# A change to a kernel

A Trainium2 kernel in raw Bass. Each change is traced through the code before it is run; then its result is given, and at the end why.

## The inputs

From the reference program:

~~~python
D_MODEL = 1024
BATCH = 1
SEQ = 256
DEPTH = 2
HEAD_DIM = 64
N_HEADS = D_MODEL // HEAD_DIM
N_HEADS_DIL = (3 * N_HEADS) // 4
N_HEADS_FOX = N_HEADS - N_HEADS_DIL
D_DIL = N_HEADS_DIL * HEAD_DIM
D_FOX = N_HEADS_FOX * HEAD_DIM
D_MIX = D_DIL + D_FOX
D_PROJ = 3 * D_DIL + 3 * D_FOX + N_HEADS_FOX
DILATED_PATTERNS = ((128, 1), (512, 4), (2048, 16))
BLOCK = 128
ROPE_THETA = 10000.0
N_EXPERTS = 16
N_GROUPS = 4
EXPERTS_PER_GROUP = N_EXPERTS // N_GROUPS
TOP_K = 2
D_FF_EXPERT = D_MODEL
DEEPNORM_ALPHA = (2.0 * DEPTH) ** 0.25
DEEPNORM_BETA = (8.0 * DEPTH) ** -0.25
LN_EPS = 1e-5
RMS_EPS = 1e-6
kernel_name = 'hymba_longnet_fox_grouped_moe_deepnorm'
_drawn_inputs = setup_inputs
def setup_inputs(seed: int = 0) -> dict:
    key = jax.random.key(seed)
    ks = jax.random.split(key, 16)
    f32 = jnp.float32
    def nrm(k, shape, scale):
        return jax.random.normal(k, shape, f32) * scale
    x = jax.random.normal(ks[0], (BATCH, SEQ, D_MODEL), f32)
    col_scale = jnp.concatenate([
        jnp.ones((2 * D_DIL,), f32), jnp.full((D_DIL,), DEEPNORM_BETA, f32),
        jnp.ones((2 * D_FOX,), f32), jnp.full((D_FOX,), DEEPNORM_BETA, f32),
        jnp.ones((N_HEADS_FOX,), f32)])
    w_in = nrm(ks[1], (DEPTH, D_MODEL, D_PROJ), D_MODEL ** -0.5) * col_scale
    b_forget = 3.0 + nrm(ks[2], (DEPTH, N_HEADS_FOX), 0.5)
    g_dil = 1.0 + nrm(ks[3], (DEPTH, D_DIL), 0.02)
    g_fox = 1.0 + nrm(ks[4], (DEPTH, D_FOX), 0.02)
    w_out = nrm(ks[5], (DEPTH, D_MIX, D_MODEL), D_MIX ** -0.5 * DEEPNORM_BETA)
    ln1_g = 1.0 + nrm(ks[6], (DEPTH, D_MODEL), 0.02)
    ln1_b = nrm(ks[7], (DEPTH, D_MODEL), 0.02)
    w_router = nrm(ks[8], (D_MODEL, N_EXPERTS), D_MODEL ** -0.5)
    b_router = nrm(ks[9], (N_EXPERTS,), 0.01)
    w_gate = nrm(ks[10], (DEPTH, N_EXPERTS, D_MODEL, D_FF_EXPERT), D_MODEL ** -0.5)
    w_up = nrm(ks[11], (DEPTH, N_EXPERTS, D_MODEL, D_FF_EXPERT), D_MODEL ** -0.5)
    w_down = nrm(ks[12], (DEPTH, N_EXPERTS, D_FF_EXPERT, D_MODEL), D_FF_EXPERT ** -0.5 * DEEPNORM_BETA)
    ln2_g = 1.0 + nrm(ks[13], (DEPTH, D_MODEL), 0.02)
    ln2_b = nrm(ks[14], (DEPTH, D_MODEL), 0.02)
    return {'x': x, 'w_in': w_in, 'b_forget': b_forget, 'g_dil': g_dil, 'g_fox': g_fox,
            'w_out': w_out, 'ln1_g': ln1_g, 'ln1_b': ln1_b, 'w_router': w_router,
            'b_router': b_router, 'w_gate': w_gate, 'w_up': w_up, 'w_down': w_down,
            'ln2_g': ln2_g, 'ln2_b': ln2_b}
def setup_inputs(seed=0):
    import zlib
    import numpy as np
    out = dict(_drawn_inputs(seed))
    spreads = {}
    factors = {'g_fox': 3.08, 'g_dil': 3.034}
    for name, (base, spread) in spreads.items():
        noise = np.random.default_rng([zlib.crc32(name.encode()), seed]).standard_normal(out[name].shape)
        drawn = base * np.exp(spread * noise) if base else spread * noise
        out[name] = __import__('jax').numpy.asarray(drawn.astype(out[name].dtype))
    for name, factor in factors.items():
        out[name] = (out[name] * factor).astype(out[name].dtype)
    return out
~~~

## The kernel

This version passes the check below. Parts that the changes do not touch are left out, as marked.

~~~python
from contextlib import ExitStack
import numpy as np
import concourse.bass as bass
from concourse import mybir
ALU = mybir.AluOpType
ACT = mybir.ActivationFunctionType
AX = mybir.AxisListType
F32 = mybir.dt.float32
I32 = mybir.dt.int32
P = 128
DEPTH, SEQ, D = 2, 256, 1024
HD = 64
N_DIL, N_FOX = 12, 4
HEADS = N_DIL + N_FOX
PAIRS = HEADS // 2
D_DIL, D_FOX = N_DIL * HD, N_FOX * HD
Q_DIL, K_DIL, V_DIL = 0, D_DIL, 2 * D_DIL
Q_FOX = 3 * D_DIL
K_FOX, V_FOX = Q_FOX + D_FOX, Q_FOX + 2 * D_FOX
ZF = V_FOX + D_FOX
TB = SEQ // P
KB = D // P
CH = 512
PAIRS_DIL = N_DIL // 2
UNITS = 2 * TB
QK_SLOT = (2, 3, 4, 6, 8, 9, 10, 11)
V_SLOT = ((0, 1), (5, 7))
NEXP, NGRP, EPG = 16, 4, 4
W = 64
T = 32
MOST = NEXP + (2 * SEQ - 1) // (P + 1)
ITEMS = MOST + 1
SLOTS = 16
AT_ONCE = 2
EVEN, UP, DOWN, ODD = 0, 4, 8, 12
TURNS = NEXP + 1
GATE_TURNS = NEXP // 2 + 1
ALPHA = (2.0 * DEPTH) ** 0.25
LN_EPS, RMS_EPS = 1e-5, 1e-6
INV_SCALE = 8.0
NEG = -1e30
SKEYS = P + SEQ
C_ID, C_AID = 0, P
C_TRI0 = 2 * P
C_MDIL = C_TRI0 + SEQ
C_MFOX = C_MDIL + SKEYS
C_COS = C_MFOX + SKEYS
C_SIN = C_COS + SEQ
C_ROT = C_SIN + SEQ
C_IOTA = C_ROT + P
C_PLACES = C_IOTA + SEQ
C_UP = C_PLACES + 4 * P
C_LO = C_UP + 8 * 16
C_L16 = C_LO + 8 * 16
C_ODD = C_L16 + NEXP * NEXP
C_END = C_ODD + NEXP
def constants():
# ... lines 58 to 68 left out
        at = b * P
# ... lines 70 to 84 left out
    t[:, C_UP:C_UP + 128] = np.tile((i4[None] > i4[:, None]).astype(np.float32).ravel(), 8)
    t[:, C_LO:C_LO + 128] = np.tile((i4[None] < i4[:, None]).astype(np.float32).ravel(), 8)
# ... lines 87 to 90 left out
def pair_cols(p):
    if p < PAIRS_DIL:
        return Q_DIL + p * P, K_DIL + p * P
    return Q_FOX + (p - PAIRS_DIL) * P, K_FOX + (p - PAIRS_DIL) * P
def slots_of(w, blocks):
    *lead, rows, cols = w.shape
    w = w.reshape(*lead, rows // (blocks * P), blocks, P, cols)
    return np.ascontiguousarray(np.moveaxis(w, -2, -3)).reshape(*lead, rows // (blocks * P), P, blocks * cols)
# ... lines 99 to 122 left out
def build(nc, x, w_in, w_out, w_gate, w_up, w_down, small, router, ln, consts, out):
    with ExitStack() as ctx:
        def sb(name, shape, dt=F32):
            return ctx.enter_context(nc.sbuf_tensor(name, shape, dt))
        def sem(name):
            return ctx.enter_context(nc.semaphore(name))
# ... lines 129 to 163 left out
        wr_sum = sb("wr_sum", [P, 2, NEXP])
        wr_tot = sb("wr_tot", [P, 2, NEXP])
        sel = sb("sel", [P, TB, NEXP])
        rank_tab = sb("rank_tab", [P, TB, NEXP])
        gate_tab = sb("gate_tab", [P, TB, NEXP])
        nsub = sb("nsub", [P, 2, NEXP])
        wide_shift = sb("wide_shift", [P, 1])
        wide = sb("wide", [P, NEXP + 1])
        kind_step = sb("kind_step", [P, 2, NEXP])
        itab = sb("itab", [P, 4, ITEMS])
        startf = sb("startf", [P, DEPTH + 1])
        start_i = sb("start_i", [P, DEPTH + 1], I32)
        n_i = sb("n_i", [P, DEPTH], I32)
        expert_i = sb("expert_i", [P, DEPTH * ITEMS], I32)
        kind_i = sb("kind_i", [P, DEPTH * ITEMS], I32)
        odd_i = sb("odd_i", [P, NEXP], I32)
        last_i = sb("last_i", [P, DEPTH * ITEMS], I32)
        v_tok = work[:, 0:2048].rearrange("p (t c) -> p t c", t=TB)
        raw = work[:, 0:2048].rearrange("p (t c) -> p t c", t=TB)
        oT = work[:, 2048:4096].rearrange("p (k s) -> p k s", k=KB)
        qk_raw = work[:, 4096:5120].rearrange("p (b s) -> p b s", b=2)
        turned_sin = work[:, 5120:5632]
        sq = work[:, 5632:6144].rearrange("p (b s) -> p b s", b=2)
        cum_by_head = work[0:N_FOX, 2048:3072].rearrange("p (f s) -> p f s", f=N_FOX)
        zflat = work[:]
        xg = zflat[:, 0:1024].rearrange("p (k s) -> p k s", k=KB)
        silu = zflat[:, 1024:2048]
        act = zflat[:, 2048:3072]
        act_t = zflat[:, 3072:4096]
# ... lines 193 to 196 left out
        lo = ctx.enter_context(nc.psum_tensor("lo", [P, 4, 512], F32))
        acc = ctx.enter_context(nc.psum_tensor("acc", [P, 4, 512], F32))
# ... lines 199 to 202 left out
        tri0 = cst[:, C_TRI0:C_TRI0 + SEQ]
        ones = cst[:, C_TRI0 + P:C_TRI0 + 2 * P]
# ... lines 205 to 212 left out
        h_ready = sem("h_ready")
# ... lines 214 to 253 left out
        sel_ready = sem("sel_ready")
        ranks_done = sem("ranks_done")
        counts_done = sem("counts_done")
        plan_ready = sem("plan_ready")
        dve_step = sem("dve_step")
        place_ready, gathered, xg_ready = sem("place_ready"), sem("gathered"), sem("xg_ready")
# ... lines 260 to 263 left out
        passed = sem("passed")
# ... lines 265 to 269 left out
        CONST_LOADS = 2
        SMALL = 16
        block = ctx.enter_context(nc.Block())
        @block.sync
        def _(sp):
            for s in range(SLOTS):
                sp.sem_inc(ring_free[s], 1)
            sp.sem_inc(proj_done, 1)
            def load_small(layer):
                sp.dma_start(params[:], small[bass.ds(layer, 1)].rearrange("l p n -> p (l n)")).then_inc(small_full, 16)
            sp.dma_start(cst[:, C_ID:C_ID + P], consts[:, C_ID:C_ID + P]).then_inc(ident_full, 16)
            sp.dma_start(h[:], x_v).then_inc(x_full, 16)
            def load_matrix(layer, m, expert, first, turn):
                for i in range(4 // AT_ONCE):
                    s = first + i * AT_ONCE
                    for free in ring_free[s:s + AT_ONCE]:
                        sp.wait_ge(free, turn)
                    src = expert_v[m][:, bass.ds(layer, 1), bass.ds(expert, 1), i, :]
                    sp.dma_start(ring[:, s:s + AT_ONCE, :].rearrange("p s n -> p (s n)"),
                                 src.rearrange("p l e f -> p (l e f)")).then_inc(ring_full[s], 16)
            with sp.Fori(0, DEPTH) as l:
                turn = sp.snap(l * TURNS + 1)
                gate_turn = sp.snap(l * GATE_TURNS + 1)
                for s in range(ODD):
                    if s == 2:
                        sp.wait_ge(proj_done, 2 * l + 1)
                        load_small(l)
                    if s == 4:
                        sp.sem_inc(passed, 1)
                        with sp.If(l < 1):
                            sp.dma_start(cst[:, P:C_END], consts[:, P:C_END]).then_inc(const_full, 16)
                            sp.dma_start(rparams[:], router).then_inc(const_full, 16)
                        sp.sem_inc(passed, 1)
                    sp.wait_ge(ring_free[s], gate_turn if s < UP else turn)
                    src = w_in_v[:, bass.ds(l, 1), s, :]
                    sp.dma_start(ring[:, s, :], src.rearrange("p l n -> p (l n)")).then_inc(ring_full[s], 16)
                for q in range(4):
                    sp.wait_ge(ring_free[ODD + q], gate_turn)
                    src = w_out_v[:, bass.ds(l, 1), q, :]
                    sp.dma_start(ring[:, ODD + q, :], src.rearrange("p l n -> p (l n)")).then_inc(ring_full[ODD + q], 16)
                load_matrix(l, 0, 0, EVEN, sp.snap(gate_turn + 1))
                load_matrix(l, 1, 0, UP, sp.snap(turn + 1))
                load_matrix(l, 2, 0, DOWN, sp.snap(turn + 1))
                load_matrix(l, 0, 1, ODD, sp.snap(gate_turn + 1))
                with sp.Fori(0, NEXP // 2 - 1) as j:
                    for i, first in ((1, EVEN), (2, ODD)):
                        load_matrix(l, 0, sp.snap(2 * j + i + 1), first, sp.snap(gate_turn + j + 2))
                        load_matrix(l, 1, sp.snap(2 * j + i), UP, sp.snap(turn + 2 * j + i + 1))
                        load_matrix(l, 2, sp.snap(2 * j + i), DOWN, sp.snap(turn + 2 * j + i + 1))
                load_matrix(l, 1, NEXP - 1, UP, sp.snap(turn + NEXP))
                load_matrix(l, 2, NEXP - 1, DOWN, sp.snap(turn + NEXP))
            sp.wait_ge(h_ready, 2 + 4 * DEPTH)
            sp.dma_start(out_v, h[:]).then_inc(out_full, 16)
            sp.wait_ge(out_full, 16)
        @block.gpsimd
        def _(pool):
            def load_norm(layer, which):
                for i in range(2):
                    v = ln[bass.ds(layer, 1), 2 * which + i]
                    pool.dma_start(ln_gb[:, i, :], v.rearrange("l d -> (l d)").partition_broadcast(P)).then_inc(ln_full, 16)
            with pool.Fori(0, DEPTH) as l:
                pool.wait_ge(h_ready, 4 * l + 2)
                pool.sem_inc(passed, 1)
                load_norm(l, 0)
                pool.wait_ge(h_ready, 4 * l + 4)
                pool.sem_inc(passed, 1)
                load_norm(l, 1)
        @block.tensor
        def _(pe):
            def turn_block(src, t, release=None):
                for b in range(2):
# ... lines 341 to 346 left out
                    mm.then_inc(turned, 1)
            def seed(t):
                for half in range(2):
                    nc.tensor.matmul(acc[:, 2 * t + half, :], alpha_ident, h[:, t, half * 512:(half + 1) * 512],
                                     start=True, stop=False, skip_group_check=True)
            def full_of(s, fulls):
                return fulls[2] if s % AT_ONCE else fulls[UP <= s < ODD]
# ... lines 354 to 385 left out
            def rotate(l, p, release):
# ... lines 387 to 393 left out
                nc.tensor.matmul(acc[:, 2, SEQ:2 * SEQ], rotate_by, qk_raw[:, p % 2, SEQ:2 * SEQ], start=False,
                                 stop=True, skip_group_check=True).then_inc(rot_done, 1)
            def scores(l, p):
                if p < PAIRS_DIL:
# ... lines 398 to 434 left out
            def sum_squares(g):
# ... lines 436 to 439 left out
                mm.then_inc(ssq_done, 1)
            def mix(l, t, ks, banks, first, last, fulls):
                for k in ks:
                    if t == 0 and k % 2 == 0:
                        pe.wait_ge(ring_full[ODD + k // 2], full_of(ODD + k // 2, fulls))
                    pe.wait_ge(o_copied, PAIRS * l + k + 1)
                    for half in range(2):
# ... lines 447 to 449 left out
                    if t == 1 and k in (1, 3):
                        mm.then_inc(ring_free[ODD + k // 2], 1)
                return mm
            def gather(ks, release=None):
                for k in ks:
                    for t in range(TB):
                        mm = nc.tensor.matmul(lo[:, 2 + k // 4, (k % 4) * P:(k % 4 + 1) * P],
                                              h[:, t, k * P:(k + 1) * P], place_t[:, t],
                                              start=(k % 4 == 0 and t == 0), stop=(t == 1), skip_group_check=True)
                        if release is not None and k == ks[0] and t == 0:
                            mm.then_inc(release, 1)
                    if k % 4 == 3:
                        mm.then_inc(gathered, 1)
# ... lines 463 to 468 left out
            def turn_gates():
                for t in range(TB):
                    mm = nc.tensor.transpose(lo[:, 3, t * P:(t + 1) * P], place_tg[:, t], ident)
                mm.then_inc(placeT_done, 1)
            def quarter(at, bank, lhsT, s, col, start, stop):
                return nc.tensor.matmul(lo[at * T:(at + 1) * T, bank, :], lhsT, ring[:, s, col:col + 512],
                                        start=start, stop=stop, skip_group_check=True)
            def tiny_gate_up(first, gate_full, full):
                for i in range(4):
                    if i % AT_ONCE == 0:
                        pe.wait_ge(ring_full[first + i], gate_full)
                        pe.wait_ge(ring_full[UP + i], full)
                    for kk in range(2):
                        k = 2 * i + kk
                        x_k, col, ends = xg[:, k, 0:T], kk * D, (k == 0, k == KB - 1)
                        quarter(2, 0, x_k, first + i, col, *ends)
                        gate = quarter(3, 0, x_k, first + i, col + 512, *ends)
                        up0 = quarter(0, 0, x_k, UP + i, col, *ends)
                        up1 = quarter(1, 0, x_k, UP + i, col + 512, *ends)
                    if i < 3:
                        gate.then_inc(ring_free[first + i], 1)
                        up1.then_inc(ring_free[UP + i], 1)
                    else:
                        gate.then_inc(gate_done, 1)
                        up0.then_inc(ring_free[first + 3], 1)
                        up1.then_inc(up_done, 1)
            def tiny_item(full, g, turn):
                pe.wait_ge(place_ready, turn + 1)
                gather(range(3), ring_free[UP + 3])
                pe.wait_ge(act_ready, g + 1)
                turn_gates()
                for b in range(4):
                    mm = nc.tensor.transpose(lo[:, 1, b * W:(b + 1) * W], act[0:W, b * P:(b + 1) * P], ident[0:W, 0:W])
                mm.then_inc(act_turned, 1)
                gather(range(3, 4))
                pe.wait_ge(act_t_ready, g + 1)
                for s in range(4):
                    if s % AT_ONCE == 0:
                        pe.wait_ge(ring_full[DOWN + s], full)
                    for half in range(2):
                        for kk in range(2):
                            f = 2 * s + kk
                            at = (f % 4) * W + (f // 4) * T
                            mm = quarter(2 * half + kk, 0, act_t[:, at:at + T], DOWN + s, kk * D + half * 512,
                                         s == 0, s == 3)
                    mm.then_inc(down_done if s == 3 else ring_free[DOWN + s], 1)
                pe.wait_ge(placeT_ready, g + 1)
                gather(range(4, KB), ring_free[DOWN + 3])
                scatter_halves(g)
            def scatter_halves(g):
# ... lines 519 to 524 left out
                mm.then_inc(scattered, 1)
            def narrow_gate(first, gate_full, full):
                for i in range(4):
                    if i % AT_ONCE == 0:
                        pe.wait_ge(ring_full[first + i], gate_full)
                    for kk in range(2):
                        k = 2 * i + kk
                        mm = halves(0, xg[:, k, 0:W], first + i, kk, k == 0, k == KB - 1)
                    mm.then_inc(gate_done if i == 3 else ring_free[first + i], 1)
                pe.wait_ge(ring_full[UP], full)
                halves(1, xg[:, 0, 0:W], UP, 0, True, False).then_inc(ring_free[first + 3], 1)
            def narrow_item(full, g, turn):
                for i in range(4):
                    if i >= 1 and i % AT_ONCE == 0:
                        pe.wait_ge(ring_full[UP + i], full)
                    for k in range(max(2 * i, 1), 2 * i + 2):
                        mm = halves(1, xg[:, k, 0:W], UP + i, k % 2, False, k == KB - 1)
                    mm.then_inc(up_done if i == 3 else ring_free[UP + i], 1)
                pe.wait_ge(place_ready, turn + 1)
                gather(range(3), ring_free[UP + 3])
                pe.wait_ge(act_ready, g + 1)
                for b in range(4):
                    mm = nc.tensor.transpose(lo[:, 1, b * P:(b + 1) * P], act[:, b * P:(b + 1) * P], ident)
                mm.then_inc(act_turned, 1)
                turn_gates()
                gather(range(3, 4))
                pe.wait_ge(act_t_ready, g + 1)
                for s in range(4):
                    if s % AT_ONCE == 0:
                        pe.wait_ge(ring_full[DOWN + s], full)
                    for kk in range(2):
                        f = 2 * s + kk
                        at = (f % 4) * P + (f // 4) * W
                        mm = halves(0, act_t[:, at:at + W], DOWN + s, kk, f == 0, f == KB - 1)
                    mm.then_inc(down_done if s == 3 else ring_free[DOWN + s], 1)
                pe.wait_ge(placeT_ready, g + 1)
                gather(range(4, KB), ring_free[DOWN + 3])
                scatter_halves(g)
            def wide_product(bank, lhsT, s, kk, start, stop):
# ... lines 564 to 567 left out
                return mm
            def wide_gate(last, first, gate_full, full):
                for i in range(4):
                    if i % AT_ONCE == 0:
                        pe.wait_ge(ring_full[first + i], gate_full)
                    for kk in range(2):
                        k = 2 * i + kk
                        mm = wide_product(0, xg[:, k, :], first + i, kk, k == 0, k == KB - 1)
                    if i == 3:
                        mm.then_inc(gate_done, 1)
                    elif last:
                        mm.then_inc(ring_free[first + i], 1)
                pe.wait_ge(ring_full[UP], full)
                mm = wide_product(2, xg[:, 0, :], UP, 0, True, False)
                if last:
                    mm.then_inc(ring_free[first + 3], 1)
            def wide_item(last, full, g, turn):
                for i in range(4):
                    if i >= 1 and i % AT_ONCE == 0:
                        pe.wait_ge(ring_full[UP + i], full)
                    for k in range(max(2 * i, 1), 2 * i + 2):
                        mm = wide_product(2, xg[:, k, :], UP + i, k % 2, False, k == KB - 1)
                    if i == 3:
                        mm.then_inc(up_done, 1)
                    elif last:
                        mm.then_inc(ring_free[UP + i], 1)
                pe.wait_ge(act_ready, g + 1)
                for b in range(KB):
                    mm = nc.tensor.transpose(lo[:, b // 4, (b % 4) * P:(b % 4 + 1) * P], act[:, b * P:(b + 1) * P],
                                             ident)
                    if last and b == 0:
                        mm.then_inc(ring_free[UP + 3], 1)
                mm.then_inc(act_turned, 1)
                turn_gates()
                pe.wait_ge(place_ready, turn + 1)
                gather(range(4))
                pe.wait_ge(act_t_ready, g + 1)
                for s in range(4):
                    if s % AT_ONCE == 0:
                        pe.wait_ge(ring_full[DOWN + s], full)
                    for kk in range(2):
                        f = 2 * s + kk
                        mm = wide_product(0, act_t[:, f * P:(f + 1) * P], DOWN + s, kk, f == 0, f == KB - 1)
                    if s == 3:
                        mm.then_inc(down_done, 1)
                    elif last:
                        mm.then_inc(ring_free[DOWN + s], 1)
                pe.wait_ge(placeT_ready, g + 1)
                gather(range(4, KB), ring_free[DOWN + 3] if last else None)
                pe.wait_ge(y_ready, g + 1)
                for t in range(TB):
                    for half in range(2):
                        mm = nc.tensor.matmul(acc[:, 2 * t + half, :], place_gt[:, t * P:(t + 1) * P],
                                              y[:, half * 512:(half + 1) * 512],
                                              start=False, stop=True, skip_group_check=True)
                mm.then_inc(scattered, 1)
# ... lines 624 to 631 left out
            def logits(t, ks):
                for k in ks:
                    mm = nc.tensor.matmul(lo[:, 1 - t, 0:NEXP], actT[:, k, t * P:(t + 1) * P],
                                          wr_ln[:, k, :], start=(k == 0), stop=(k == KB - 1), skip_group_check=True)
                if ks[-1] == KB - 1:
                    mm.then_inc(logits_done, 1)
# ... lines 638 to 645 left out
            def sum_decay(l):
# ... lines 647 to 658 left out
                nc.tensor.matmul(acc[:, 0, P + SEQ:P + SEQ + 2 * NEXP], ones, wr_sum[:].rearrange("p a e -> p (a e)"),
                                 start=False, stop=True, skip_group_check=True).then_inc(cum_done, 1)
            def spread_decay(l):
                pe.wait_ge(cum_read, l + 1)
# ... lines 663 to 668 left out
            with pe.Fori(0, DEPTH) as l:
                pe.wait_ge(plan_ready, l + 1)
                start = pe.value_load(start_i[0:1, bass.ds(l, 1)], min_val=0, max_val=MOST * DEPTH)
                gate_full = pe.snap(l * (16 * GATE_TURNS) + 16)
                fulls = (gate_full, pe.snap(l * (16 * TURNS) + 16), pe.snap(l * 16 + 16))
                first_half, second_half = range(4), range(4, KB)
                pe.wait_ge(h_ready, 4 * l + 1)
                turn_block(h, 0)
                pe.wait_ge(actT_act, 8 * l + 2)
                values(l, 0, first_half, fulls)
                pe.wait_ge(h_ready, 4 * l + 2)
                turn_block(h, 1)
                values(l, 0, second_half, fulls)
# ... lines 682 to 727 left out
                mix(l, 0, (6, 7), y_banks[0], 6, 7, fulls).then_inc(proj_done, 1)
                mix(l, 1, (4, 5), x_banks[1], 0, 5, fulls).then_inc(dil_done, 1)
                pe.wait_ge(raw_ready, 2 * l + 1)
                turn_raw(0, (acc[:, 0, :], lo[:, 1, :]), ring_free[ODD + 2])
                mix(l, 1, (6, 7), y_banks[1], 6, 7, fulls).then_inc(proj_done, 1)
                pe.wait_ge(actT_act, 8 * l + 6)
                logits(0, first_half)
                pe.wait_ge(raw_ready, 2 * l + 2)
                turn_raw(1, y_banks[1], ring_free[ODD + 3])
                logits(0, second_half)
                pe.wait_ge(actT_act, 8 * l + 8)
                logits(1, range(KB))
                for t in range(TB):
                    pe.wait_ge(h_ready, 4 * l + 3 + t)
                    seed(t)
                pe.wait_ge(sel_ready, l + 1)
                both = sel[:].rearrange("p t e -> p (t e)")
                nc.tensor.matmul(lo[:, 0, 0:2 * NEXP], tri0[:, 0:P], both, start=True, stop=False, skip_group_check=True)
                nc.tensor.matmul(lo[:, 0, NEXP:2 * NEXP], ones, sel[:, 0, :], start=False, stop=True,
                                 skip_group_check=True).then_inc(ranks_done, 1)
                for t in range(TB):
                    mm = nc.tensor.matmul(lo[:, 1, 0:NEXP], ones, sel[:, t, :], start=(t == 0), stop=(t == 1),
                                          skip_group_check=True)
                mm.then_inc(counts_done, 1)
                turn0 = pe.snap(start + l + 1)
                pe.wait_ge(place_ready, turn0)
                gather(range(KB))
                pe.wait_ge(plan_ready, l + 2)
                n = pe.value_load(n_i[0:1, bass.ds(l, 1)], min_val=NEXP, max_val=MOST)
                with pe.Fori(0, n) as j:
                    g = pe.snap(start + j)
                    turn = pe.snap(turn0 + j)
                    expert = pe.value_load(expert_i[0:1, bass.ds(l * ITEMS + j, 1)], min_val=0, max_val=NEXP - 1)
                    kind = pe.value_load(kind_i[0:1, bass.ds(l * ITEMS + j, 1)], min_val=0, max_val=3)
                    odd = pe.snap(expert % 2)
                    full = pe.snap(l * (16 * TURNS) + expert * 16 + 32)
                    even_full = pe.snap(l * (16 * GATE_TURNS) + expert * 8 + 32)
                    odd_full = pe.snap(l * (16 * GATE_TURNS) + expert * 8 + 24)
                    pe.wait_ge(xg_ready, turn)
                    with pe.If(kind < 1):
                        with pe.If(odd < 1):
                            tiny_gate_up(EVEN, even_full, full)
                        with pe.Else():
                            tiny_gate_up(ODD, odd_full, full)
                        tiny_item(full, g, turn)
                    with pe.Else():
                        last = pe.value_load(last_i[0:1, bass.ds(l * ITEMS + j, 1)], min_val=0, max_val=1)
                        with pe.If(kind < 2):
                            with pe.If(odd < 1):
                                narrow_gate(EVEN, even_full, full)
                            with pe.Else():
                                narrow_gate(ODD, odd_full, full)
                            narrow_item(full, g, turn)
                        with pe.Else():
                            with pe.If(last > 0):
                                with pe.If(odd < 1):
                                    wide_gate(True, EVEN, even_full, full)
                                with pe.Else():
                                    wide_gate(True, ODD, odd_full, full)
                                wide_item(True, full, g, turn)
                            with pe.Else():
                                with pe.If(odd < 1):
                                    wide_gate(False, EVEN, even_full, full)
                                with pe.Else():
                                    wide_gate(False, ODD, odd_full, full)
                                wide_item(False, full, g, turn)
        @block.scalar
        def _(a):
            def root(out_ap, in_ap):
                return nc.scalar.activation(out_ap, in_ap, ACT.Sqrt)
            def ln_root_of(l, which, t):
                a.wait_ge(var_ready, 4 * l + 2 * which + t + 1)
                root(lnt[:, 1, t:t + 1], lnt[:, 0, t:t + 1]).then_inc(ln_root, 1)
            def copy_turned(l, use, t, banks):
                for b, bank in enumerate(banks):
                    a.wait_ge(turned, 8 * l + 4 * use + 2 * t + b + 1)
                    nc.scalar.copy(actT[:, 4 * b:4 * b + 4, t * P:(t + 1) * P], bank.rearrange("p (k s) -> p k s", k=4)
                                   ).then_inc(actT_act, 1)
            def copy_values(l, u):
                a.wait_ge(v_done, UNITS * l + u + 1)
                c, t = u // TB, u % TB
                nc.scalar.copy(v_tok[:, t, c * CH:(c + 1) * CH], acc[:, 3 if u else 1, :]).then_inc(v_copied, 1)
# ... lines 810 to 844 left out
            def rms_roots(l, g):
                a.wait_ge(ms_ready, 2 * l + g + 1)
                root(rms[:, 1, g, :], rms[:, 0, g, :]).then_inc(rms_root, 1)
            with a.Fori(0, DEPTH) as l:
                a.wait_ge(plan_ready, l + 1)
                start = a.value_load(start_i[0:1, bass.ds(l, 1)], min_val=0, max_val=MOST * DEPTH)
                for t in range(TB):
# ... lines 852 to 877 left out
                ln_root_of(l, 0, 0)
                copy_turned(l, 1, 0, (acc[:, 0, :], lo[:, 1, :]))
                copy_turned(l, 1, 1, (lo[:, 2, :], lo[:, 3, :]))
                ln_root_of(l, 0, 1)
                a.wait_ge(shifted, l + 1)
                nc.scalar.activation(rt[:, 1], rt[:, 0], ACT.Exp, scale=-1.0).then_inc(router_exp, 1)
                a.wait_ge(gathered, a.snap(2 * start + 2 * l + 2))
                for b in range(2):
                    op = nc.scalar.copy(xg[:, 4 * b:4 * b + 4, :], lo[:, 2 + b, :].rearrange("p (k s) -> p k s", k=4))
                op.then_inc(xg_ready, 1)
                a.wait_ge(plan_ready, l + 2)
                a.sem_inc(passed, 1)
                n = a.value_load(n_i[0:1, bass.ds(l, 1)], min_val=NEXP, max_val=MOST)
                with a.Fori(0, n) as j:
                    g = a.snap(start + j)
                    kind = a.value_load(kind_i[0:1, bass.ds(l * ITEMS + j, 1)], min_val=0, max_val=3)
                    with a.If(kind < 1):
                        a.wait_ge(gate_done, g + 1)
                        nc.scalar.activation(silu[0:W, 0:512], lo[W:P, 0, :], ACT.Silu).then_inc(silu_done, 1)
                        a.wait_ge(act_turned, g + 1)
                        nc.scalar.copy(act_t[:, 0:4 * W], lo[:, 1, 0:4 * W]).then_inc(act_t_ready, 1)
                    with a.Else():
                        with a.If(kind < 2):
                            a.wait_ge(gate_done, g + 1)
                            nc.scalar.activation(silu[:, 0:512], lo[:, 0, :], ACT.Silu).then_inc(silu_done, 1)
                            a.wait_ge(act_turned, g + 1)
                            nc.scalar.copy(act_t[:, 0:512], lo[:, 1, :]).then_inc(act_t_ready, 1)
                        with a.Else():
                            a.wait_ge(gate_done, g + 1)
                            for half in range(2):
# ... lines 908 to 916 left out
        def _(v):
            DVE_STEPS = 108
            steps = [0]
            base = [0]
            def step(ins):
                steps[0] += 1
                ins.then_inc(dve_step, 1)
                v.wait_ge(dve_step, base[0] + steps[0])
# ... lines 925 to 931 left out
            def norm_apply(l, which, t, src):
# ... lines 933 to 937 left out
                nc.vector.scalar_tensor_tensor(out=h[:, t, :], in0=h[:, t, :], scalar=lnt[:, 2, t:t + 1],
                                               in1=ln_gb[:, 1, :], op0=ALU.mult, op1=ALU.add).then_inc(h_ready, 1)
            def layer_norm(l, which, t, src):
                norm_stats(l, which, t, src)
                norm_apply(l, which, t, src)
# ... lines 943 to 1006 left out
            def ranks(dst, src, n):
# ... lines 1008 to 1016 left out
                step(nc.vector.tensor_reduce(dst, ca.rearrange("p (n j) -> p n j", j=4), AX.X, ALU.add))
            def place_tokens(expert, kind):
                for t in range(TB):
                    op = nc.vector.tensor_scalar(place_t[:, t], places[:, bass.ds(kind * P, P)],
                                                 rank_tab[:, t, bass.ds(expert, 1)], None, ALU.is_equal)
                op.then_inc(place_ready, 1)
            def place_gates(expert, kind):
                for t in range(TB):
                    nc.vector.tensor_scalar(place_tg[:, t], places[:, bass.ds(kind * P, P)],
                                            rank_tab[:, t, bass.ds(expert, 1)], gate_tab[:, t, bass.ds(expert, 1)],
                                            ALU.is_equal, ALU.mult)
            def copy_gathered(turn, half):
                v.wait_ge(gathered, turn * 2 + half + 1)
                op = nc.vector.tensor_copy(xg[:, 4 * half:4 * half + 4, :],
                                           lo[:, 2 + half, :].rearrange("p (k s) -> p k s", k=4))
                if half == 1:
                    op.then_inc(xg_ready, 1)
            def copy_gates(g):
                v.wait_ge(placeT_done, g + 1)
                nc.vector.tensor_copy(place_gt, lo[:, 3, 0:SEQ]).then_inc(placeT_ready, 1)
            nc.vector.memset(startf[:], 0.0)
            nc.vector.memset(wide[:], 0.0)
            nc.vector.memset(start_i[:], 0)
            nc.vector.memset(itab[:], 0.0).then_inc(plan_ready, 1)
            v.wait_ge(x_full, 16)
            nc.vector.memset(nsub[:, 0], 0.0).then_inc(h_ready, 1)
            nc.vector.memset(nsub[:, 1], 0.0).then_inc(h_ready, 1)
            with v.Fori(0, DEPTH) as l:
                base[0] = v.snap(l * DVE_STEPS)
                v.wait_ge(plan_ready, l + 1)
                start = v.value_load(start_i[0:1, bass.ds(l, 1)], min_val=0, max_val=MOST * DEPTH)
                v.wait_ge(forget_z, l + 1)
                step(nc.vector.tensor_tensor(fg[:, 0], acc[:, 0, 0:TB * N_FOX].rearrange("p (t n) -> p t n", t=TB),
                                             bf.to_broadcast([P, TB, N_FOX]), ALU.add))
                nc.vector.tensor_scalar(fg[:, 1], fg[:, 0], -1.0, 0.0, ALU.mult, ALU.max)
                nc.vector.scalar_tensor_tensor(out=fg[:, 2], in0=fg[:, 0], scalar=-1.0, in1=fg[:, 0],
# ... lines 1053 to 1130 left out
                nc.vector.scalar_tensor_tensor(out=sel[:].rearrange("p t (g i) -> p (t g) i", i=4),
                                               in0=in_grp.rearrange("p (g i) -> p g i", i=4), scalar=1.5, in1=chosen,
                                               op0=ALU.is_lt, op1=ALU.mult).then_inc(sel_ready, 1)
                v.wait_ge(ranks_done, l + 1)
                step(nc.vector.tensor_tensor(rank_tab[:],
                                             lo[:, 0, 0:TB * NEXP].rearrange("p (t e) -> p t e", t=TB), sel[:],
                                             ALU.mult))
                for t in range(TB):
                    nc.vector.tensor_scalar(place_t[:, t, 0:W], iota[:, 0:W], rank_tab[:, t, 0:1], None, ALU.is_equal)
                v.wait_ge(counts_done, l + 1)
                step(nc.vector.tensor_scalar(wide_shift[:], lo[:, 1, 0:1], W + 0.5, float(W), ALU.is_gt,
                                             ALU.mult))
                for t in range(TB):
                    op = nc.vector.tensor_scalar(place_t[:, t, W:P], iota[:, 0:W], wide_shift[:],
                                                 rank_tab[:, t, 0:1], ALU.add, ALU.is_equal)
                op.then_inc(place_ready, 1)
                turn0 = v.snap(start + l + 1)
                count = lo[:, 1, 0:NEXP]
# ... lines 1149 to 1155 left out
                step(nc.vector.tensor_tensor(upto, cst[:, C_L16:C_L16 + 256].rearrange("p (e f) -> p e f", e=NEXP),
                                             nsub[:, 0].unsqueeze(1).to_broadcast([P, NEXP, NEXP]), ALU.mult))
                step(nc.vector.tensor_reduce(nsub[:, 1], upto, AX.X, ALU.add))
                ended, ends = (pscratch[:, c:c + ITEMS * NEXP].rearrange("p (i e) -> p i e", i=ITEMS)
                               for c in (256, 768))
                cum = nsub[:, 1].unsqueeze(1).to_broadcast([P, ITEMS, NEXP])
                count_i = iota[:, 0:ITEMS].unsqueeze(2).to_broadcast([P, ITEMS, NEXP])
                nc.vector.tensor_tensor(ends, cum, count_i, ALU.is_equal)
                step(nc.vector.tensor_tensor(ended, cum, count_i, ALU.is_lt))
                nc.vector.tensor_reduce(itab[:, 2], ends, AX.X, ALU.add)
                step(nc.vector.tensor_reduce(itab[:, 0], ended, AX.X, ALU.add))
                step(nc.vector.tensor_tensor(ended, ended, kind_step[:, 1].unsqueeze(1).to_broadcast([P, ITEMS, NEXP]),
                                             ALU.mult))
                step(nc.vector.tensor_reduce(itab[:, 1], ended, AX.X, ALU.add))
                step(nc.vector.scalar_tensor_tensor(out=itab[:, 3], in0=itab[:, 1], scalar=wide[:, 0:1],
                                                    in1=iota[:, 0:ITEMS], op0=ALU.add, op1=ALU.add))
                own = l * ITEMS
                nc.vector.tensor_copy(odd_i[:], cst[:, C_ODD:C_END])
                nc.vector.tensor_scalar(expert_i[:, bass.ds(own, ITEMS)], itab[:, 0], NEXP - 1.0, None, ALU.min)
                nc.vector.tensor_scalar(kind_i[:, bass.ds(own, ITEMS)], itab[:, 3], -1.0, 0.0, ALU.add, ALU.max)
                nc.vector.tensor_copy(last_i[:, bass.ds(own, ITEMS)], itab[:, 2])
                nc.vector.tensor_copy(n_i[:, bass.ds(l, 1)], nsub[:, 1, NEXP - 1:NEXP])
                step(nc.vector.tensor_tensor(startf[:, bass.ds(l + 1, 1)], startf[:, bass.ds(l, 1)],
                                             nsub[:, 1, NEXP - 1:NEXP], ALU.add))
                nc.vector.tensor_copy(start_i[:, bass.ds(l + 1, 1)], startf[:, bass.ds(l + 1, 1)]
                                      ).then_inc(plan_ready, 1)
                step(nc.vector.tensor_tensor(rt[:, 5].rearrange("p t (g i) -> p (t g) i", i=4),
                                             best.rearrange("p (g i) -> p g i", i=4), chosen, ALU.mult))
                step(nc.vector.tensor_reduce(r2[:, 3], rt[:, 5], AX.X, ALU.add))
                step(nc.vector.reciprocal(r2[:, 4], r2[:, 3]))
                step(nc.vector.tensor_tensor(gate_tab[:], rt[:, 5],
                                             r2[:, 4].unsqueeze(2).to_broadcast([P, TB, NEXP]), ALU.mult))
                v.wait_ge(plan_ready, l + 2)
                v.wait_ge(gathered, turn0 * 2)
                v.sem_inc(passed, 1)
                n = v.value_load(n_i[0:1, bass.ds(l, 1)], min_val=NEXP, max_val=MOST)
                with v.Fori(0, n) as j:
                    g = v.snap(start + j)
                    turn = v.snap(turn0 + j)
                    at = v.snap(l * ITEMS + j)
                    kind = v.value_load(kind_i[0:1, bass.ds(at, 1)], min_val=0, max_val=3)
                    place_gates(v.value_load(expert_i[0:1, bass.ds(at, 1)], min_val=0, max_val=NEXP - 1), kind)
                    place_tokens(v.value_load(expert_i[0:1, bass.ds(at + 1, 1)], min_val=0, max_val=NEXP - 1),
                                 v.value_load(kind_i[0:1, bass.ds(at + 1, 1)], min_val=0, max_val=3))
                    v.wait_ge(up_done, g + 1)
                    v.wait_ge(silu_done, g + 1)
                    v.sem_inc(passed, 1)
                    with v.If(kind < 1):
                        nc.vector.tensor_tensor(act[0:W, 0:512], lo[0:W, 0, :], silu[0:W, 0:512], ALU.mult
                                                ).then_inc(act_ready, 1)
                        copy_gates(g)
                        copy_gathered(turn, 0)
                        v.wait_ge(down_done, g + 1)
                        nc.vector.tensor_copy(y[:, 0:512], lo[:, 0, :]).then_inc(y_ready, 1)
# ... lines 1210 to 1234 left out
_INS = ['x', 'w_in', 'b_forget', 'g_dil', 'g_fox', 'w_out', 'ln1_g', 'ln1_b', 'w_router', 'b_router',
        'w_gate', 'w_up', 'w_down', 'ln2_g', 'ln2_b']
def kernel(**inputs):
# ... lines 1238 to 1242 left out
    for name, a in lay_out(inputs).items():
        arrays[f"in_{name}_dram"] = a
        args.append(nc.dram_tensor(f"in_{name}_dram", a.shape, _mybir.dt.from_np(a.dtype), kind="ExternalInput").ap())
    args.append(nc.dram_tensor("out_dram", (1, SEQ, D), F32, kind="ExternalOutput").ap())
# ... lines 1247 to 1250 left out
~~~

## The check

Each version is built for the chip and then run in the instruction-level simulator with its race detector on. The run must end, and the outputs must be finite and agree with the reference within bounds. A version can fail by a data race, a semaphore race, a deadlock, NaN or inf, wrong values, a read of memory that it has not written, or a refusal by the build. The simulator fills memory that was never written with NaN and refuses most reads of bytes that still belong to an earlier tile. The race detector takes semaphore waits and drains, with what follows from them, as order. Queue order serves between TensorE's matmuls and transposes, except in the row-tile case below; on another engine it does not order a compute instruction's write after an earlier compute instruction's read, whatever the distance. It also counts as data races, when nothing orders them, two engines on one PSUM bank and 32-partition quadrant, reads included; two matmuls from different row tiles of one tiling mode into one bank and quadrant; and two Pool instructions in which different Q7 cores both read or both write the same 16 partitions, the cores being counted from each operand's start partition. A wait on an engine's compute instruction covers its earlier compute instructions. Most reads of SBUF or PSUM bytes last written under another tensor's name are refused, padding included.

## Change 1, to the kernel above

~~~diff
--- before.py
+++ after.py
@@ -30,6 +30,7 @@
 T = 32
 MOST = NEXP + (2 * SEQ - 1) // (P + 1)
 ITEMS = MOST + 1
+NO_KIND = 4
 SLOTS = 16
 AT_ONCE = 2
 EVEN, UP, DOWN, ODD = 0, 4, 8, 12
@@ -173,11 +174,11 @@
         itab = sb("itab", [P, 4, ITEMS])
         startf = sb("startf", [P, DEPTH + 1])
         start_i = sb("start_i", [P, DEPTH + 1], I32)
-        n_i = sb("n_i", [P, DEPTH], I32)
-        expert_i = sb("expert_i", [P, DEPTH * ITEMS], I32)
-        kind_i = sb("kind_i", [P, DEPTH * ITEMS], I32)
+        n_i = sb("n_i", [P, 2 * DEPTH], I32)
+        expert_i = sb("expert_i", [P, DEPTH * ITEMS + 1], I32)
+        kind_i = sb("kind_i", [P, DEPTH * ITEMS + 1], I32)
         odd_i = sb("odd_i", [P, NEXP], I32)
-        last_i = sb("last_i", [P, DEPTH * ITEMS], I32)
+        last_i = sb("last_i", [P, DEPTH * ITEMS + 1], I32)
         v_tok = work[:, 0:2048].rearrange("p (t c) -> p t c", t=TB)
         raw = work[:, 0:2048].rearrange("p (t c) -> p t c", t=TB)
         oT = work[:, 2048:4096].rearrange("p (k s) -> p k s", k=KB)
@@ -737,60 +738,67 @@
                 logits(0, second_half)
                 pe.wait_ge(actT_act, 8 * l + 8)
                 logits(1, range(KB))
-                for t in range(TB):
-                    pe.wait_ge(h_ready, 4 * l + 3 + t)
-                    seed(t)
-                pe.wait_ge(sel_ready, l + 1)
-                both = sel[:].rearrange("p t e -> p (t e)")
-                nc.tensor.matmul(lo[:, 0, 0:2 * NEXP], tri0[:, 0:P], both, start=True, stop=False, skip_group_check=True)
-                nc.tensor.matmul(lo[:, 0, NEXP:2 * NEXP], ones, sel[:, 0, :], start=False, stop=True,
-                                 skip_group_check=True).then_inc(ranks_done, 1)
-                for t in range(TB):
-                    mm = nc.tensor.matmul(lo[:, 1, 0:NEXP], ones, sel[:, t, :], start=(t == 0), stop=(t == 1),
-                                          skip_group_check=True)
-                mm.then_inc(counts_done, 1)
                 turn0 = pe.snap(start + l + 1)
-                pe.wait_ge(place_ready, turn0)
-                gather(range(KB))
-                pe.wait_ge(plan_ready, l + 2)
-                n = pe.value_load(n_i[0:1, bass.ds(l, 1)], min_val=NEXP, max_val=MOST)
-                with pe.Fori(0, n) as j:
-                    g = pe.snap(start + j)
-                    turn = pe.snap(turn0 + j)
-                    expert = pe.value_load(expert_i[0:1, bass.ds(l * ITEMS + j, 1)], min_val=0, max_val=NEXP - 1)
-                    kind = pe.value_load(kind_i[0:1, bass.ds(l * ITEMS + j, 1)], min_val=0, max_val=3)
-                    odd = pe.snap(expert % 2)
-                    full = pe.snap(l * (16 * TURNS) + expert * 16 + 32)
-                    even_full = pe.snap(l * (16 * GATE_TURNS) + expert * 8 + 32)
-                    odd_full = pe.snap(l * (16 * GATE_TURNS) + expert * 8 + 24)
-                    pe.wait_ge(xg_ready, turn)
-                    with pe.If(kind < 1):
-                        with pe.If(odd < 1):
-                            tiny_gate_up(EVEN, even_full, full)
+                with pe.Fori(0, 2) as real:
+                    with pe.If(real > 0):
+                        pe.wait_ge(sel_ready, l + 1)
+                        both = sel[:].rearrange("p t e -> p (t e)")
+                        nc.tensor.matmul(lo[:, 0, 0:2 * NEXP], tri0[:, 0:P], both, start=True, stop=False, skip_group_check=True)
+                        nc.tensor.matmul(lo[:, 0, NEXP:2 * NEXP], ones, sel[:, 0, :], start=False, stop=True,
+                                         skip_group_check=True).then_inc(ranks_done, 1)
+                        for t in range(TB):
+                            mm = nc.tensor.matmul(lo[:, 1, 0:NEXP], ones, sel[:, t, :], start=(t == 0), stop=(t == 1),
+                                                  skip_group_check=True)
+                        mm.then_inc(counts_done, 1)
+                        pe.wait_ge(place_ready, turn0)
+                        gather(range(KB))
+                        for t in range(TB):
+                            pe.wait_ge(h_ready, 4 * l + 3 + t)
+                            seed(t)
+                        pe.wait_ge(plan_ready, l + 2)
+                        pe.sem_inc(passed, 1)
+                    n = pe.value_load(n_i[0:1, bass.ds(2 * l + real, 1)], min_val=1, max_val=MOST)
+                    with pe.Fori(0, n) as j:
+                        g = pe.snap(start + j)
+                        turn = pe.snap(turn0 + j)
+                        at = pe.snap(real * (l * ITEMS + j + 1))
+                        expert = pe.value_load(expert_i[0:1, bass.ds(at, 1)], min_val=0, max_val=NEXP - 1)
+                        kind = pe.value_load(kind_i[0:1, bass.ds(at, 1)], min_val=0, max_val=NO_KIND)
+                        odd = pe.value_load(odd_i[0:1, bass.ds(expert, 1)], min_val=0, max_val=1)
+                        full = pe.snap(l * (16 * TURNS) + expert * 16 + 32)
+                        even_full = pe.snap(l * (16 * GATE_TURNS) + expert * 8 + 32)
+                        odd_full = pe.snap(l * (16 * GATE_TURNS) + expert * 8 + 24)
+                        with pe.If(kind < 1):
+                            pe.wait_ge(xg_ready, turn)
+                            with pe.If(odd < 1):
+                                tiny_gate_up(EVEN, even_full, full)
+                            with pe.Else():
+                                tiny_gate_up(ODD, odd_full, full)
+                            tiny_item(full, g, turn)
                         with pe.Else():
-                            tiny_gate_up(ODD, odd_full, full)
-                        tiny_item(full, g, turn)
-                    with pe.Else():
-                        last = pe.value_load(last_i[0:1, bass.ds(l * ITEMS + j, 1)], min_val=0, max_val=1)
-                        with pe.If(kind < 2):
-                            with pe.If(odd < 1):
-                                narrow_gate(EVEN, even_full, full)
+                            last = pe.value_load(last_i[0:1, bass.ds(at, 1)], min_val=0, max_val=1)
+                            with pe.If(kind < 2):
+                                pe.wait_ge(xg_ready, turn)
+                                with pe.If(odd < 1):
+                                    narrow_gate(EVEN, even_full, full)
+                                with pe.Else():
+                                    narrow_gate(ODD, odd_full, full)
+                                narrow_item(full, g, turn)
                             with pe.Else():
-                                narrow_gate(ODD, odd_full, full)
-                            narrow_item(full, g, turn)
-                        with pe.Else():
-                            with pe.If(last > 0):
-                                with pe.If(odd < 1):
-                                    wide_gate(True, EVEN, even_full, full)
-                                with pe.Else():
-                                    wide_gate(True, ODD, odd_full, full)
-                                wide_item(True, full, g, turn)
-                            with pe.Else():
-                                with pe.If(odd < 1):
-                                    wide_gate(False, EVEN, even_full, full)
-                                with pe.Else():
-                                    wide_gate(False, ODD, odd_full, full)
-                                wide_item(False, full, g, turn)
+                                with pe.If(kind < NO_KIND):
+                                    pe.wait_ge(xg_ready, turn)
+                                    with pe.If(last > 0):
+                                        with pe.If(odd < 1):
+                                            wide_gate(True, EVEN, even_full, full)
+                                        with pe.Else():
+                                            wide_gate(True, ODD, odd_full, full)
+                                        wide_item(True, full, g, turn)
+                                    with pe.Else():
+                                        with pe.If(odd < 1):
+                                            wide_gate(False, EVEN, even_full, full)
+                                        with pe.Else():
+                                            wide_gate(False, ODD, odd_full, full)
+                                        wide_item(False, full, g, turn)
         @block.scalar
         def _(a):
             def root(out_ap, in_ap):
@@ -887,10 +895,10 @@
                 op.then_inc(xg_ready, 1)
                 a.wait_ge(plan_ready, l + 2)
                 a.sem_inc(passed, 1)
-                n = a.value_load(n_i[0:1, bass.ds(l, 1)], min_val=NEXP, max_val=MOST)
+                n = a.value_load(n_i[0:1, bass.ds(2 * l + 1, 1)], min_val=NEXP, max_val=MOST)
                 with a.Fori(0, n) as j:
                     g = a.snap(start + j)
-                    kind = a.value_load(kind_i[0:1, bass.ds(l * ITEMS + j, 1)], min_val=0, max_val=3)
+                    kind = a.value_load(kind_i[0:1, bass.ds(l * ITEMS + j + 1, 1)], min_val=0, max_val=3)
                     with a.If(kind < 1):
                         a.wait_ge(gate_done, g + 1)
                         nc.scalar.activation(silu[0:W, 0:512], lo[W:P, 0, :], ACT.Silu).then_inc(silu_done, 1)
@@ -1037,6 +1045,11 @@
             nc.vector.memset(startf[:], 0.0)
             nc.vector.memset(wide[:], 0.0)
             nc.vector.memset(start_i[:], 0)
+            nc.vector.memset(n_i[:], 1)
+            nc.vector.memset(expert_i[:], 0)
+            nc.vector.memset(odd_i[:], 0)
+            nc.vector.memset(last_i[:], 0)
+            nc.vector.memset(kind_i[:], NO_KIND)
             nc.vector.memset(itab[:], 0.0).then_inc(plan_ready, 1)
             v.wait_ge(x_full, 16)
             nc.vector.memset(nsub[:, 0], 0.0).then_inc(h_ready, 1)
@@ -1169,12 +1182,12 @@
                 step(nc.vector.tensor_reduce(itab[:, 1], ended, AX.X, ALU.add))
                 step(nc.vector.scalar_tensor_tensor(out=itab[:, 3], in0=itab[:, 1], scalar=wide[:, 0:1],
                                                     in1=iota[:, 0:ITEMS], op0=ALU.add, op1=ALU.add))
-                own = l * ITEMS
+                own = l * ITEMS + 1
                 nc.vector.tensor_copy(odd_i[:], cst[:, C_ODD:C_END])
                 nc.vector.tensor_scalar(expert_i[:, bass.ds(own, ITEMS)], itab[:, 0], NEXP - 1.0, None, ALU.min)
                 nc.vector.tensor_scalar(kind_i[:, bass.ds(own, ITEMS)], itab[:, 3], -1.0, 0.0, ALU.add, ALU.max)
                 nc.vector.tensor_copy(last_i[:, bass.ds(own, ITEMS)], itab[:, 2])
-                nc.vector.tensor_copy(n_i[:, bass.ds(l, 1)], nsub[:, 1, NEXP - 1:NEXP])
+                nc.vector.tensor_copy(n_i[:, bass.ds(2 * l + 1, 1)], nsub[:, 1, NEXP - 1:NEXP])
                 step(nc.vector.tensor_tensor(startf[:, bass.ds(l + 1, 1)], startf[:, bass.ds(l, 1)],
                                              nsub[:, 1, NEXP - 1:NEXP], ALU.add))
                 nc.vector.tensor_copy(start_i[:, bass.ds(l + 1, 1)], startf[:, bass.ds(l + 1, 1)]
@@ -1188,11 +1201,11 @@
                 v.wait_ge(plan_ready, l + 2)
                 v.wait_ge(gathered, turn0 * 2)
                 v.sem_inc(passed, 1)
-                n = v.value_load(n_i[0:1, bass.ds(l, 1)], min_val=NEXP, max_val=MOST)
+                n = v.value_load(n_i[0:1, bass.ds(2 * l + 1, 1)], min_val=NEXP, max_val=MOST)
                 with v.Fori(0, n) as j:
                     g = v.snap(start + j)
                     turn = v.snap(turn0 + j)
-                    at = v.snap(l * ITEMS + j)
+                    at = v.snap(l * ITEMS + j + 1)
                     kind = v.value_load(kind_i[0:1, bass.ds(at, 1)], min_val=0, max_val=3)
                     place_gates(v.value_load(expert_i[0:1, bass.ds(at, 1)], min_val=0, max_val=NEXP - 1), kind)
                     place_tokens(v.value_load(expert_i[0:1, bass.ds(at + 1, 1)], min_val=0, max_val=NEXP - 1),
~~~

### Trace

1. The hunks, in order.
- Constant `NO_KIND = 4`.
- `n_i` grows to `[P, 4]`; `expert_i`, `kind_i`, `last_i` grow to `DEPTH * ITEMS + 1` = 41 columns (MOST = 16 + 511 // 129 = 19, ITEMS = 20).
- TensorE: an outer `Fori(0, 2) as real`. Ranks, counts, `gather`, `seed` and the `plan_ready` wait go under `If(real > 0)`, and `seed` moves after `gather`. New index `at`, `odd` loaded from `odd_i`, `xg_ready` waits moved into the branches, new `If(kind < NO_KIND)`, new `pe.sem_inc(passed, 1)`. Touches `lo` banks 0 to 3 and `acc` banks 0 to 3.
- ScalarE: reads `n_i[2l+1]` and `kind_i[l*ITEMS+j+1]`.
- VectorE preamble: five memsets on `n_i`, `expert_i`, `odd_i`, `last_i`, `kind_i`.
- VectorE plan: `own = l*ITEMS + 1`, count written to `n_i[2l+1]`.
- VectorE item loop: `n_i[2l+1]`, `at = l*ITEMS + j + 1`.

2. Indices. VectorE writes columns 1..20 for l = 0 and 21..40 for l = 1; the last column of 41 is 40. Its look-ahead reads `at + 1` = l*20 + j + 2, with j at most 18: 20 for l = 0, 40 for l = 1. Both lie in the layer's own written range. TensorE with real = 1 reads l*20 + j + 1, the same column as ScalarE and VectorE for item j. `n_i` columns 1 and 3 hold counts; columns 0 and 2 keep the memset value 1. Column 0 of the three tables is written only by the preamble.

3. The dummy trip, real = 0. `n = n_i[2l]` = 1, j = 0, `at` = 0 * (...) = 0. So `expert` = 0, `kind` = 4, and `odd = odd_i[0]`. `kind < 1` is false, so `last_i[0]` = 0 is loaded; `kind < 2` and `kind < NO_KIND` are false. No matmul, wait or increment runs, and the counts of `gate_done`, `gathered` and `ring_free` stay as before. The bounds `min_val=1` and `max_val=NO_KIND` cover the values 1 and 4.

4. Are the bytes of the dummy trip written before they are read? All five memsets precede `memset(itab[:], 0.0).then_inc(plan_ready, 1)` on VectorE, and the TensorE layer loop opens with `pe.wait_ge(plan_ready, l + 1)`. A wait on a compute instruction covers its engine's earlier compute instructions, so the preamble values are in place for l = 0.

5. Is a dummy read overwritten without order? `n_i[2l]`, `expert_i[0]`, `kind_i[0]` and `last_i[0]` are never rewritten. `odd_i` differs: `tensor_copy(odd_i[:], cst[:, C_ODD:C_END])` rewrites all 16 columns in every layer, column 0 included. In the passing version no printed line reads `odd_i`, so this pair is new. The order has to come from a semaphore chain. TensorE runs the load of `odd_i[0]` (real = 0), then in real = 1 the counts matmuls with `mm.then_inc(counts_done, 1)`. VectorE runs `v.wait_ge(counts_done, l + 1)` before the plan, and the copy follows that wait. The load fills a register on the TensorE sequencer ahead of those matmuls in its instruction stream. The Trainium skill does not say when such a load counts as complete. The chain load, matmul, `counts_done`, copy closes the pair if the load counts as complete before the later matmul. For the real trips of layer 0, the loads of `odd_i[expert]` precede layer 1's `counts_done` increment by the same chain. The real loads follow `pe.wait_ge(plan_ready, l + 2)`, whose increment sits on the `start_i` copy after the `odd_i` copy.

6. The new write-after-write pairs on VectorE: memsets against the later plan writes to the same tables. Between them stand `step(...)` calls that wait on `dve_step`, the first in the layer loop on `fg[:, 0]`, and that wait covers the memsets. The memsets carry no `step`, so `DVE_STEPS = 108` is unchanged. Integer memsets into I32 SBUF tensors are 4-byte writes of values 0, 1 and 4.

7. The value of `odd`. `C_ODD` spans NEXP columns and `odd_i` is its integer copy, standing in for `expert % 2`. The lines in `constants` that fill it are left out. `cst[:, P:C_END]` is loaded in full by the sync queue, so the bytes are written.

8. The moved `seed`, and the waits that move with it. Before the change, `h_ready >= 4l+3` and `4l+4` preceded ranks and `gather`. Now `gather(range(KB))`, which reads `h[:, t, ...]` for both t, follows only `sel_ready >= l+1` and `place_ready >= turn0`. Does it read `h` before `norm_apply(l, 0, t)` has written it? In the passing code TensorE waited for `h_ready >= 4l+4` before incrementing `ranks_done`. VectorE waits on `ranks_done` directly after the `sel_ready` instruction. Both `h_ready` increments therefore stand before `v.wait_ge(ranks_done, l + 1)` in VectorE order, or the passing version would deadlock. The `place_ready` increment comes after that wait, and `pe.wait_ge(place_ready, turn0)` covers the earlier writes of `h`. For l = 0, turn0 = 0 + 0 + 1 = 1, met by the first increment. For l = 1, turn0 = n0 + 2, one past the 1 + n0 increments of layer 0.

9. Ranks and counts now start earlier, writing `lo` banks 0 and 1, which held the logits. VectorE's reads of the logits feed `sel`, so they precede the `sel_ready` instruction that TensorE waits on. ScalarE's `copy_turned` read of `lo[:, 1, :]` is covered by `actT_act >= 8l+8`. No printed VectorE line between `sel_ready` and the `ranks_done` wait touches these banks, since none stands there. Both `norm_apply` calls are thus before `sel_ready` as well, and `sel_ready` subsumes the moved `h_ready` waits.

10. `seed` later in the stream. It writes `acc` banks 0 to 3 with `start=True` after `gather`, which uses `lo` banks 2 and 3. The item's matmuls and transposes ahead of its scatter write `lo` only, so the written-bits of `acc` are untouched between `seed` and the first scatter with `start=False`. While `seed` runs, ScalarE copies `lo[:, 2+b]` and VectorE reads `lo[:, 1]`: different banks from `acc`. `h` is rewritten only by the second norm, after the scatters that follow `seed`. The `h_ready` waits are already met, so no cycle forms.

11. Semaphores. Every real kind 0..3 still waits on `xg_ready >= turn` before reading `xg`; kinds 2 and 3 satisfy `kind < 4`. `passed` is incremented by four engines already and no printed line waits on it; the TensorE increment follows the `plan_ready` wait. That wait lies inside `If(real > 0)` but executes before the real-trip loads of `n_i[2l+1]` and the tables.

12. The build. TensorE now nests three dynamic loops and forms a product of two run-time values for `at`; `%` goes away and one load is added. The Trainium skill does not say how many registers the sequencer offers. The range of `at` is 0..39, inside 41 columns. SBUF growth is a few words per partition.

13. Weighing. No certain fault was found. The riskiest new access is the dummy load of `odd_i[0]` against the VectorE copy into `odd_i`, closed by `v.wait_ge(counts_done, l + 1)` provided the load counts as ordered before the later matmul. Next comes register pressure at build time. The moved `seed` is closed by `pe.wait_ge(place_ready, turn0)`. The forecast is that this version passes.

Verdict before the run: it passes the check (chance of passing: 70 in 100).

### Result

The version passed the check. It also gave the right result on a Trainium2 chip.

## Why change 1 passed

A near version read memory that it had not written, or went out of bounds:

~~~text
RuntimeError: Attempt to read data for sbuf tensor odd_i (id: 48) accessed memory that's uninitialized
~~~

From that version to this one:

~~~diff
--- before.py
+++ after.py
@@ -1048,4 +1048,6 @@
             nc.vector.memset(n_i[:], 1)
             nc.vector.memset(expert_i[:], 0)
+            nc.vector.memset(odd_i[:], 0)
+            nc.vector.memset(last_i[:], 0)
             nc.vector.memset(kind_i[:], NO_KIND)
             nc.vector.memset(itab[:], 0.0).then_inc(plan_ready, 1)
~~~

The change adds a dummy trip, `real` = 0, in which TensorE loads table entries before its `pe.wait_ge(plan_ready, l + 2)`. There `at` = 0, so it loads `expert_i[0]`, `kind_i[0]` = 4 and `odd_i[0]`, and, since `kind < 1` is false, `last_i[0]`. In layer 0 the copy `tensor_copy(odd_i[:], cst[:, C_ODD:C_END])` cannot have run yet: it follows `v.wait_ge(counts_done, l + 1)`, and `counts_done` is incremented only under `If(real > 0)`. The sole earlier writer is `memset(odd_i[:], 0)`, ordered by `memset(itab[:], 0.0).then_inc(plan_ready, 1)` and `pe.wait_ge(plan_ready, l + 1)`.

The rule is the check's: a `value_load` of bytes never written fails, even where the value goes unused, as `odd` does for kind 4. The near version lacks this memset, and its message names `odd_i` as uninitialized; the reader is likely the dummy load, the first printed read of that tensor. It also lacks `memset(last_i[:], 0)`. The plan writes columns 1 to 40 only, so `last_i[0]` would stay unwritten; that load comes after the `odd_i` load, so it likely fails next (not run).

In the kernel before the change no printed line reads `odd_i`, and `last_i` is loaded only after the wait on `plan_ready` for `l + 2`, at columns the plan had written.

The trace in hindsight. Step 4 decided it, on the dummy reads listed in step 3. Step 13 ranked the dummy load of `odd_i[0]` against the VectorE copy as the riskiest access; the near run shows that the same load also needed a first write, which `memset(odd_i[:], 0)` gives and step 4 had covered. The result settles step 5's doubt on load ordering for the detector and step 12's on registers. Step 7 rested on left-out lines of `constants`; steps 8 and 9 inferred the place of `norm_apply` from the earlier version not deadlocking.

To carry over. When a change adds a dummy trip that runs before the plan is written, list every `value_load` on the path taken, including those whose value goes unused, and find for each column a write that a wait orders ahead of it.
